# FFN weight stream: new interleaving of narrow and wide steps, and split, earlier loading of the second wide block's weight sums

A Trainium2 kernel in Tile, reviewed for correctness before it was run.

## The reference

~~~python
import jax, jax.numpy as jnp
from jax import lax
import numpy as np
D_MODEL = 1024
BATCH = 1
SEQ = 256
DEPTH = 2
D_FF = 2816
FFN_RESID = 0.5
EPS = 1e-6
GM_WIDTH = 512
GM_GROUPS = 4
GM_GROUP_DIM = GM_WIDTH // GM_GROUPS
GM_CHUNK = 128
MLA_HEADS = 8
MLA_Q_RANK = 384
MLA_KV_RANK = 256
MLA_NOPE = 64
MLA_ROPE = 32
MLA_QK_DIM = MLA_NOPE + MLA_ROPE
MLA_V = 64
MLA_WIDTH = MLA_HEADS * MLA_V
ROPE_THETA = 10000.0
Q_BLOCK = 128
SSD_HEADS = 8
SSD_HEAD_DIM = 64
SSD_INNER = SSD_HEADS * SSD_HEAD_DIM
SSD_GROUPS = 2
SSD_STATE = 128
SSD_CONV = 4
SSD_CHUNK = 128
SSD_CONV_DIM = SSD_INNER + 2 * SSD_GROUPS * SSD_STATE
N_BRANCH = 3
BRANCH_WIDTH = 512
IN_WIDTHS = (2 * GM_WIDTH, MLA_Q_RANK, MLA_KV_RANK, MLA_ROPE, SSD_INNER, SSD_CONV_DIM, SSD_HEADS, N_BRANCH * D_MODEL)
IN_COLS = sum(IN_WIDTHS)
IN_OFFSETS = tuple(int(v) for v in np.cumsum(IN_WIDTHS)[:-1])
kernel_name = 'hybrid_gmlp_mla_ssd_macaron'
def rms_norm(x, gain):
    xf = x.astype(jnp.float32)
    y = xf * lax.rsqrt(jnp.mean(xf * xf, axis=-1, keepdims=True) + EPS)
    return (y * gain.astype(jnp.float32)).astype(x.dtype)
def swiglu_ffn(h, w_in, w_out):
    gate, up = jnp.split(h @ w_in, 2, axis=-1)
    return (jax.nn.silu(gate) * up) @ w_out
def apply_rope(x, cos, sin):
    x1, x2 = jnp.split(x, 2, axis=-1)
    return jnp.concatenate([x1 * cos - x2 * sin, x2 * cos + x1 * sin], axis=-1)
def gmlp_mixer(uv, v_gain, w_s, b_s):
    bsz, s, _ = uv.shape
    u, v = jnp.split(jax.nn.gelu(uv, approximate=False), 2, axis=-1)
    v = rms_norm(v, v_gain).reshape(bsz, s // GM_CHUNK, GM_CHUNK, GM_GROUPS, GM_GROUP_DIM)
    causal = jnp.tril(jnp.ones((GM_CHUNK, GM_CHUNK), dtype=bool))
    w = jnp.where(causal[None], w_s, 0.0).astype(v.dtype)
    sp = jnp.einsum('gts,bcsgd->bctgd', w, v) + b_s.T[:, :, None].astype(v.dtype)
    return u * sp.reshape(bsz, s, GM_WIDTH)
def blocked_causal_attention(q, k, v):
    bsz, s, nh, dqk = q.shape
    dv = v.shape[-1]
    nb = s // Q_BLOCK
    scale = dqk ** -0.5
    qb = q.reshape(bsz, nb, Q_BLOCK, nh, dqk).transpose(1, 0, 3, 2, 4)
    kt = k.transpose(0, 2, 1, 3)
    vt = v.transpose(0, 2, 1, 3)
    kpos = jnp.arange(s)
    def one_block(args):
        qi, i = args
        sc = jnp.einsum('bhqd,bhkd->bhqk', qi, kt, preferred_element_type=jnp.float32) * scale
        qpos = i * Q_BLOCK + jnp.arange(Q_BLOCK)
        sc = jnp.where(kpos[None, :] <= qpos[:, None], sc, -jnp.inf)
        p = jax.nn.softmax(sc, axis=-1).astype(vt.dtype)
        return jnp.einsum('bhqk,bhkd->bhqd', p, vt)
    out = lax.map(one_block, (qb, jnp.arange(nb)))
    return out.transpose(1, 0, 3, 2, 4).reshape(bsz, s, nh * dv)
def mla_mixer(c_q, c_kv, k_rope, cos, sin, q_norm, kv_norm, w_uq, w_ukv, q_gain, k_gain):
    bsz, s, _ = c_q.shape
    q = (rms_norm(c_q, q_norm) @ w_uq).reshape(bsz, s, MLA_HEADS, MLA_QK_DIM)
    kv = (rms_norm(c_kv, kv_norm) @ w_ukv).reshape(bsz, s, MLA_HEADS, MLA_NOPE + MLA_V)
    k_nope, v = jnp.split(kv, [MLA_NOPE], axis=-1)
    k_pe = jnp.broadcast_to(k_rope[:, :, None, :], (bsz, s, MLA_HEADS, MLA_ROPE))
    k = jnp.concatenate([k_nope, k_pe], axis=-1)
    q = rms_norm(q, q_gain)
    k = rms_norm(k, k_gain)
    q = jnp.concatenate([q[..., :MLA_NOPE], apply_rope(q[..., MLA_NOPE:], cos, sin)], axis=-1)
    k = jnp.concatenate([k[..., :MLA_NOPE], apply_rope(k[..., MLA_NOPE:], cos, sin)], axis=-1)
    return blocked_causal_attention(q, k, v)
def segsum(a):
    t = a.shape[-1]
    idx = jnp.arange(t)
    ax = jnp.where(idx[:, None] > idx[None, :], a[..., :, None], 0.0)
    ss = jnp.cumsum(ax, axis=-2)
    return jnp.where(idx[:, None] >= idx[None, :], ss, -jnp.inf)
def ssd_scan(xs, dt, a_log, b_in, c_in):
    bsz, s, nh, hp = xs.shape
    ng, ns = b_in.shape[2], b_in.shape[3]
    nr = nh // ng
    nc = s // SSD_CHUNK
    a = -jnp.exp(a_log.astype(jnp.float32))
    da = (dt * a).reshape(bsz, nc, SSD_CHUNK, ng, nr).transpose(0, 3, 4, 1, 2)
    xdt = (xs * dt[..., None].astype(xs.dtype)).reshape(bsz, nc, SSD_CHUNK, ng, nr, hp)
    bc = b_in.reshape(bsz, nc, SSD_CHUNK, ng, ns)
    cc = c_in.reshape(bsz, nc, SSD_CHUNK, ng, ns)
    cs = jnp.cumsum(da, axis=-1)
    dt_ = xs.dtype
    lmat = jnp.exp(segsum(da)).astype(dt_)
    cb = jnp.einsum('bclgn,bcsgn->bgcls', cc, bc)
    y_diag = jnp.einsum('bgrcls,bcsgrp->bclgrp', cb[:, :, None] * lmat, xdt)
    decay_states = jnp.exp(cs[..., -1:] - cs).astype(dt_)
    states = jnp.einsum('bclgn,bgrcl,bclgrp->bcgrpn', bc, decay_states, xdt)
    chunk_tot = jnp.pad(cs[..., -1], ((0, 0), (0, 0), (0, 0), (1, 0)))
    decay_chunk = jnp.exp(segsum(chunk_tot)).astype(dt_)
    states0 = jnp.concatenate([jnp.zeros_like(states[:, :1]), states], axis=1)
    new_states = jnp.einsum('bgrzc,bcgrpn->bzgrpn', decay_chunk, states0)
    states_in = new_states[:, :-1]
    y_off = jnp.einsum('bclgn,bcgrpn,bgrcl->bclgrp', cc, states_in, jnp.exp(cs).astype(dt_))
    return (y_diag + y_off).reshape(bsz, s, nh, hp)
def ssd_mixer(z, xbc, dt_raw, conv_w, conv_b, dt_bias, a_log, d_skip, norm_gain):
    bsz, s, _ = xbc.shape
    xbc = lax.conv_general_dilated(xbc, conv_w[:, None, :].astype(xbc.dtype), (1,), [(SSD_CONV - 1, 0)],
                                   dimension_numbers=('NWC', 'WIO', 'NWC'), feature_group_count=SSD_CONV_DIM)
    xbc = jax.nn.silu(xbc + conv_b.astype(xbc.dtype))
    xs, b_in, c_in = jnp.split(xbc, [SSD_INNER, SSD_INNER + SSD_GROUPS * SSD_STATE], axis=-1)
    xs = xs.reshape(bsz, s, SSD_HEADS, SSD_HEAD_DIM)
    b_in = b_in.reshape(bsz, s, SSD_GROUPS, SSD_STATE)
    c_in = c_in.reshape(bsz, s, SSD_GROUPS, SSD_STATE)
    dt = jax.nn.softplus(dt_raw.astype(jnp.float32) + dt_bias.astype(jnp.float32))
    y = ssd_scan(xs, dt, a_log, b_in, c_in) + xs * d_skip[:, None].astype(xs.dtype)
    y = y.reshape(bsz, s, SSD_INNER) * jax.nn.silu(z)
    y = rms_norm(y.reshape(bsz, s, SSD_GROUPS, SSD_INNER // SSD_GROUPS), norm_gain.reshape(SSD_GROUPS, -1))
    return y.reshape(bsz, s, SSD_INNER)
def setup_inputs(seed: int = 0) -> dict:
    key = jax.random.key(seed)
    ks = jax.random.split(key, 32)
    f32 = jnp.float32
    def nrm(k, shape, scale):
        return jax.random.normal(k, shape, f32) * scale
    def gain(k, shape):
        return 1.0 + 0.05 * jax.random.normal(k, shape, f32)
    L = DEPTH
    x = jax.random.normal(ks[0], (BATCH, SEQ, D_MODEL), f32)
    offsets = jax.random.randint(ks[1], (BATCH, 1), 0, SEQ, dtype=jnp.int32)
    positions = offsets + jnp.arange(SEQ, dtype=jnp.int32)[None, :]
    dt0 = jnp.exp(jax.random.uniform(ks[2], (L, SSD_HEADS), f32, np.log(1e-3), np.log(1e-1)))
    return {
        'x': x,
        'positions': positions,
        'ffn1_norm': gain(ks[3], (L, D_MODEL)),
        'ffn1_w_in': nrm(ks[4], (L, D_MODEL, 2 * D_FF), D_MODEL ** -0.5),
        'ffn1_w_out': nrm(ks[5], (L, D_FF, D_MODEL), D_FF ** -0.5),
        'mix_norm': gain(ks[6], (L, D_MODEL)),
        'w_in': nrm(ks[7], (L, D_MODEL, IN_COLS), D_MODEL ** -0.5),
        'gm_v_norm': gain(ks[8], (L, GM_WIDTH)),
        'gm_w_s': nrm(ks[9], (L, GM_GROUPS, GM_CHUNK, GM_CHUNK), 0.5 * GM_CHUNK ** -0.5),
        'gm_b_s': 1.0 + 0.1 * jax.random.normal(ks[10], (L, GM_GROUPS, GM_CHUNK), f32),
        'mla_q_norm': gain(ks[11], (L, MLA_Q_RANK)),
        'mla_kv_norm': gain(ks[12], (L, MLA_KV_RANK)),
        'mla_w_uq': nrm(ks[13], (L, MLA_Q_RANK, MLA_HEADS * MLA_QK_DIM), MLA_Q_RANK ** -0.5),
        'mla_w_ukv': nrm(ks[14], (L, MLA_KV_RANK, MLA_HEADS * (MLA_NOPE + MLA_V)), MLA_KV_RANK ** -0.5),
        'mla_q_gain': gain(ks[15], (L, MLA_QK_DIM)),
        'mla_k_gain': gain(ks[16], (L, MLA_QK_DIM)),
        'ssd_conv_w': nrm(ks[17], (L, SSD_CONV, SSD_CONV_DIM), SSD_CONV ** -0.5),
        'ssd_conv_b': nrm(ks[18], (L, SSD_CONV_DIM), 0.02),
        'ssd_dt_bias': dt0 + jnp.log(-jnp.expm1(-dt0)),
        'ssd_a_log': jnp.log(jax.random.uniform(ks[19], (L, SSD_HEADS), f32, 1.0, 16.0)),
        'ssd_d': 1.0 + 0.1 * jax.random.normal(ks[20], (L, SSD_HEADS), f32),
        'ssd_norm': gain(ks[21], (L, SSD_INNER)),
        'w_branch': nrm(ks[22], (L, N_BRANCH, BRANCH_WIDTH, D_MODEL), BRANCH_WIDTH ** -0.5),
        'w_out': nrm(ks[23], (L, D_MODEL, D_MODEL), D_MODEL ** -0.5),
        'ffn2_norm': gain(ks[24], (L, D_MODEL)),
        'ffn2_w_in': nrm(ks[25], (L, D_MODEL, 2 * D_FF), D_MODEL ** -0.5),
        'ffn2_w_out': nrm(ks[26], (L, D_FF, D_MODEL), D_FF ** -0.5),
    }
def reference(x, positions, ffn1_norm, ffn1_w_in, ffn1_w_out, mix_norm, w_in, gm_v_norm, gm_w_s, gm_b_s,
              mla_q_norm, mla_kv_norm, mla_w_uq, mla_w_ukv, mla_q_gain, mla_k_gain,
              ssd_conv_w, ssd_conv_b, ssd_dt_bias, ssd_a_log, ssd_d, ssd_norm,
              w_branch, w_out, ffn2_norm, ffn2_w_in, ffn2_w_out):
    bsz, s, _ = x.shape
    inv_freq = 1.0 / (ROPE_THETA ** (jnp.arange(0, MLA_ROPE, 2, dtype=jnp.float32) / MLA_ROPE))
    ang = positions.astype(jnp.float32)[..., None] * inv_freq
    cos = jnp.cos(ang)[:, :, None, :].astype(x.dtype)
    sin = jnp.sin(ang)[:, :, None, :].astype(x.dtype)
    for l in range(DEPTH):
        x = x + FFN_RESID * swiglu_ffn(rms_norm(x, ffn1_norm[l]), ffn1_w_in[l], ffn1_w_out[l])
        h = rms_norm(x, mix_norm[l])
        uv, c_q, c_kv, k_rope, z, xbc, dt_raw, gates = jnp.split(h @ w_in[l], IN_OFFSETS, axis=-1)
        y_a = gmlp_mixer(uv, gm_v_norm[l], gm_w_s[l], gm_b_s[l])
        y_b = mla_mixer(c_q, c_kv, k_rope, cos, sin, mla_q_norm[l], mla_kv_norm[l], mla_w_uq[l], mla_w_ukv[l],
                        mla_q_gain[l], mla_k_gain[l])
        y_c = ssd_mixer(z, xbc, dt_raw, ssd_conv_w[l], ssd_conv_b[l], ssd_dt_bias[l], ssd_a_log[l], ssd_d[l],
                        ssd_norm[l])
        g = jax.nn.sigmoid(gates).reshape(bsz, s, N_BRANCH, D_MODEL)
        merged = (g[:, :, 0] * (y_a @ w_branch[l, 0])
                  + g[:, :, 1] * (y_b @ w_branch[l, 1])
                  + g[:, :, 2] * (y_c @ w_branch[l, 2]))
        x = x + merged @ w_out[l]
        x = x + FFN_RESID * swiglu_ffn(rms_norm(x, ffn2_norm[l]), ffn2_w_in[l], ffn2_w_out[l])
    return x
_drawn_inputs = setup_inputs
def setup_inputs(seed=0):
    import zlib
    import numpy as np
    out = dict(_drawn_inputs(seed))
    spreads = {}
    factors = {'gm_v_norm': 8.0,
     'mla_q_norm': 8.0,
     'mla_kv_norm': 6.302,
     'mla_q_gain': 8.0,
     'mla_k_gain': 8.0,
     'ssd_conv_b': 3.197}
    for name, (base, spread) in spreads.items():
        noise = np.random.default_rng([zlib.crc32(name.encode()), seed]).standard_normal(out[name].shape)
        drawn = base * np.exp(spread * noise) if base else spread * noise
        out[name] = __import__('jax').numpy.asarray(drawn.astype(out[name].dtype))
    for name, factor in factors.items():
        out[name] = (out[name] * factor).astype(out[name].dtype)
    return out
~~~

## The kernel before

This version passed the check below.

Parts that the change does not touch are left out, as marked.

~~~python
import math
from contextlib import ExitStack
import numpy as np
import concourse.bass as bass
import concourse.tile as tile
from concourse import mybir
from concourse._compat import with_exitstack
F32 = mybir.dt.float32
F32R = mybir.dt.float32r
BF16 = mybir.dt.bfloat16
I32 = mybir.dt.int32
AF = mybir.ActivationFunctionType
ALU = mybir.AluOpType
AX = mybir.AxisListType
PSUM = bass.MemoryType.PSUM
P = 128
DEPTH = 2
SEQ = 256
D = 1024
KD = D // P
HD = D // 2
DFF = 2816
KF = DFF // P
EPS = 1e-6
FFN_RESID = 0.5
H = 8
NOPE, ROPE, QK, DV = 64, 32, 96, 64
O_U, O_V, O_CQ, O_CKV, O_KR, O_Z, O_XBC, O_DT, O_G = 0, 512, 1024, 1408, 1664, 1696, 2208, 3232, 3240
VW = 276
def _mix_blocks():
    first = [O_XBC + P * i for i in range(8)]
    mid = [O_CQ + P * i for i in range(3)] + [O_CKV + P * i for i in range(2)]
    mid += [O_Z + P * i for i in range(4)] + [O_U + P * i for i in range(4)]
    gates = [O_G + D * i + HD * h for h in range(2) for i in range(3)]
    return first, mid, gates
NARROW = 7
WIDE = 2
def _ffn_order(key):
    narrow = [("n", g, c) for g in range(NARROW) for c in range(4)]
    if key == (0, 0):
        lead, gaps = 12, [[2, 1, 1, 1, 1, 1, 1]] * 2
    else:
        lead, gaps = 4, [[2] * 7, [2, 1, 1, 2, 1, 1, 2]]
    order, narrow = narrow[:lead], narrow[lead:]
    for j in range(WIDE):
        for names, n in zip((("b11", "b12"), ("t1",), ("t2",), ("t3",), ("b22",), ("b21",), ("t4",)), gaps[j]):
            order += [(name, j, c) for name in names for c in range(2)]
            order += narrow[:n]
            narrow = narrow[n:]
    assert not narrow
    return order
SUMS = ("t1", "t2", "t3", "t4")
def _plan():
    widths, units, at = [], [], {}
    def ffn(key):
        for e in _ffn_order(key):
            if e[0] not in SUMS:
                at[key, e] = len(widths)
                widths.append(1024)
            if e[0] != "b12":
                i = at[key, ("b11", *e[1:])] if e[0] == "t2" else at.get((key, e))
                units.append((e[0], (key, e), i))
        for _ in range(KF):
            units.append(("n", None, len(widths)))
# ... lines 65 to 74 left out
MID_PAIRS = [(0, 2), (2, 4), (4, 5), (5, 7), (7, 9), (9, 11), (11, 13)]
OUT_ORDER = [(0, 0), (0, 1), (1, 0), (0, 2), (0, 3), (1, 1), (1, 2), (1, 3)]
SUB_MAX = 1024
WARM = 24
@with_exitstack
def tile_trunk(ctx, tc, wst, xtok, xT, pos, pcol, prow, wsT, cst, out):
    nc = tc.nc
    act, dve, pool, pe = nc.scalar, nc.vector, nc.gpsimd, nc.tensor
    cp = ctx.enter_context(tc.tile_pool(name="cp", bufs=1))
    wp = ctx.enter_context(tc.tile_pool(name="wp", bufs=3))
    bp = ctx.enter_context(tc.tile_pool(name="bp", bufs=1))
    tp = ctx.enter_context(tc.tile_pool(name="tp", bufs=2))
    acc = ctx.enter_context(tc.tile_pool(name="acc", bufs=4, space=PSUM))
    mxp = ctx.enter_context(tc.tile_pool(name="mxp", bufs=4, space=PSUM))
    widths, units, chunk_at = _plan()
    starts, o = [], 0
    for w in widths:
        starts.append(o)
        o += P * w
    st = {"load": 0, "split": 0, "use": 0}
    raws, splits = {}, {}
    AHEAD = 3
    def pieces(i):
        return ((0, 512), (512, 1024)) if i == 0 else ((0, widths[i]),)
    def source(i):
        return wst[starts[i] : starts[i] + P * widths[i]].rearrange("(p n) -> p n", p=P)
    def load(n):
        while st["load"] < min(n, len(units)):
            u = st["load"]
            i = units[u][2]
            if i is not None:
                r = wp.tile([P, SUB_MAX], F32, name="raw", tag="raw", bufs=5)
                for a, b in pieces(i):
                    nc.sync.dma_start(out=r[:, a:b], in_=source(i)[:, a:b])
                raws[u] = r
            st["load"] += 1
    sums = {}
    def load_sums(key, j, behind=None):
        if j == 0:
            xs = [bp.tile([P, SUB_MAX], F32, name="xsum", tag=t) for t in ("vg", "zt")]
            sums[key, "y"] = bp.tile([P, 2, SUB_MAX], F32, name="ysum", tag="xbc")
        else:
            both = bp.tile([P, 2, SUB_MAX], F32, name="xsum", tag="big12b")
            xs = [both[:, c] for c in range(2)]
        for c in range(2):
            sums[key, "t1", j, c], sums[key, "t3", j, c] = xs[c], sums[key, "y"][:, c]
            if behind is not None:
                for t in (xs[c], sums[key, "y"][:, c])[: 2 - j]:
                    pool.tensor_copy(t[:, 0:1], behind)
        for name, base in (("t1", "b11"), ("t3", "b22")):
            for c in range(2):
                pool.dma_start(out=sums[key, name, j, c], in_=source(chunk_at[key, (base, j, c)]))
        for name in ("t1", "t3"):
            for c in range(2):
                pool.dma_start(out=sums[key, name, j, c], in_=source(chunk_at[key, ("b12", j, c)]), accum_op=ALU.add)
    def parts_of(r, cuts):
        hi = wp.tile([P, SUB_MAX], F32R, name="whi", tag="whi", bufs=4)
        lo = wp.tile([P, SUB_MAX], F32R, name="wlo", tag="wlo", bufs=4)
        for a, b in cuts:
            act.copy(hi[:, a:b], r[:, a:b])
            dve.tensor_tensor(lo[:, a:b], r[:, a:b], hi[:, a:b].bitcast(F32), ALU.subtract)
        return hi, lo
    def split(u):
        load(u + 1)
        kind, key, i = units[u]
        with tc.high_priority():
            if kind == "n":
                splits[u] = parts_of(raws.pop(u), pieces(i))
                return
            key, (_, j, c) = key
            full = ((0, SUB_MAX),)
            t = sums[key, "t1", j, c]
            if kind[0] == "b":
                r = raws.pop(u)
                splits[u] = parts_of(r, full)
                if kind == "b21":
                    dve.tensor_tensor(t, t, r, ALU.add)
            elif kind == "t3":
                splits[u] = parts_of(sums[key, "t3", j, c], full)
            else:
                if kind == "t2":
                    dve.tensor_tensor(t, sums[key, "t3", j, c], raws.pop(u), ALU.add)
                splits[u] = parts_of(t, full)
    def prefetch(n):
# ... lines 159 to 175 left out
    idle = cp.tile([P, 256], BF16, name="idle")
    dve.memset(idle, 0.0)
    nothing = cp.tile([P, 2], F32, name="nothing")
    pool.memset(nothing, 0.0)
    act.activation(nothing[:, 0:1], nothing[:, 1:2], AF.Silu)
    warm = mxp.tile([P, 256], F32, name="warm", tag="mx")
    for _ in range(WARM):
        pe.matmul(warm, lhsT=idle[:, :P], rhs=idle, start=True, stop=True)
    ident = cp.tile([P, P], F32, name="ident")
    nc.scalar.dma_start(out=ident, in_=cst[:, 0:P])
    pc = cp.tile([P, DEPTH, 81], F32, name="pc")
    nc.scalar.dma_start(out=pc, in_=pcol)
    x = cp.tile([P, 2, D], F32, name="x")
# ... lines 189 to 193 left out
    cs = cp.tile([P, 784], F32, name="cs")
# ... lines 195 to 197 left out
    mh32 = cp.tile([P, 32], F32, name="mhalf")
    pool.memset(mh32, -0.5)
    mhalf = mh32[:, 0:16]
    upr = cp.tile([P, P], F32R, name="upr")
    posi = cp.tile([P, 2], I32, name="posi")
    posf = cp.tile([P, 2], F32, name="posf")
    ang = cp.tile([P, 2, 16], F32, name="ang")
    rot = cp.tile([P, 2, 2, 16], F32, name="rot")
    ki = cp.tile([P, 2, 16], I32, name="ki")
    kf = cp.tile([P, 2, 16], F32, name="kf")
    cosb, sinb = rot[:, 0], rot[:, 1]
    def tables():
        nc.sync.dma_start(out=cs, in_=cst[:, P:])
        nc.scalar.dma_start(out=posi, in_=pos)
        pool.tensor_copy(upr, upper)
        pool.tensor_copy(posf, posi)
        for b in range(2):
            dve.tensor_scalar(ang[:, b], invf, posf[:, b : b + 1], None, ALU.mult)
# ... lines 216 to 229 left out
    def mix_params(l):
        row = bp.tile([P, 720], F32, name="row", tag="row")
        nc.sync.dma_start(out=row, in_=prow[:, l])
        ws = bp.tile([P, 4, P], F32, name="ws", tag="ws")
        nc.sync.dma_start(out=ws, in_=wsT[:, l])
        pool.affine_select(
            out=ws, in_=ws, pattern=[[0, 4], [1, P]], compare_op=ALU.is_ge, fill=0.0, base=0, channel_multiplier=-1
        )
        return row, ws
    def rsqrt_cols(ss, n, dim, name):
        m = tp.tile([P, n], F32, name=f"ms_{name}", tag=f"ms{n}")
        dve.tensor_scalar(m, ss, 1.0 / dim, EPS, ALU.mult, ALU.add)
        r = tp.tile([P, n], F32, name=f"rs_{name}", tag=f"rs{n}")
        pool.tensor_tensor(r, m, mhalf[:, :n], ALU.pow)
        return r
    def spread(cols, name):
        rep = tp.tile([P, 2, P], F32, name=f"rep_{name}", tag="rep")
        dve.tensor_copy(rep, cols.unsqueeze(2).broadcast_to([P, 2, P]))
        ps = mxp.tile([P, 2, P], F32, name=f"spr_{name}", tag="mx")
# ... lines 249 to 253 left out
    class Norm:
        def __init__(self, gain, full=None):
            self.gain = gain
            self.full = bp.tile([P, KD, SEQ], F32, name="xgf", tag=full) if full else None
            self.hl = bp.tile([P, KD, 2, SEQ], F32R, name="xg", tag="xg")
            self.ss = tp.tile([P, 2, 2], F32, name="nss", tag="nss")
# ... lines 260 to 263 left out
        def keep(self, j, src):
            if self.full is not None:
                act.activation(self.full[:, j], src, AF.Copy, scale=self.gain[:, j : j + 1])
        def turn(self, h, ns=range(2)):
            kept = []
            for n in ns:
                ps = mxp.tile([P, 2, SEQ], F32, name="ps_x", tag="mx")
# ... lines 271 to 278 left out
        def squares(self, h):
            for b in range(2):
                sq = tp.tile([P, HD], F32, name="xsq", tag="t")
# ... lines 282 to 285 left out
        def finish(self, rows=False):
            ss = tp.tile([P, 2], F32, name="sscol", tag="ssc")
            dve.tensor_tensor(ss, self.ss[:, :, 0], self.ss[:, :, 1], ALU.add)
            self.rc = rsqrt_cols(ss, 2, D, "x")
            if self.full is not None:
                self.nrc = tp.tile([P, 2], F32, name="nrc", tag="nrc")
                dve.tensor_scalar(self.nrc, self.rc, -1.0, None, ALU.mult)
            if rows:
                sp = spread(self.rc, "x")
                self.R = tp.tile([P, SEQ], F32, name="R", tag="R", bufs=1)
                act.copy(self.R, sp)
    def combined(nrm, n, hi, lo):
        x11, x21 = nrm.full[:, 0:4, 0:P], nrm.full[:, 0:4, P:]
        x12, x22 = nrm.full[:, 4:8, 0:P], nrm.full[:, 4:8, P:]
        if n == 0:
            o = x22
            dve.tensor_tensor(o, x22, x21, ALU.subtract)
        elif n == 1:
            o = x21
            dve.tensor_tensor(o, x11, x21, ALU.subtract)
        elif n == 2:
            o = x11
            dve.scalar_tensor_tensor(o, x22, -1.0, x11, ALU.mult, ALU.subtract)
# ... lines 309 to 320 left out
    def ffn(key, nrm, nxt, last, late, aside=None):
        ready = len(late)
        combine = ready if key != (0, 0) else 7
        parts = [None, None]
        at = bp.tile([P, 2, 2, 256], F32, name="at", tag="ut")
        turns = []
        def turn(f, aa):
            if parts[f // 12] is None:
                parts[f // 12] = bp.tile([P, 12, 2, SEQ], F32R, name=f"a{'ab'[f // 12]}", tag=f"big24{'ab'[f // 12]}")
            pt = mxp.tile([P, 2, SEQ], F32, name="ps_a", tag="mx")
# ... lines 331 to 338 left out
        def summed(t):
            return lambda k: (t[0][:, k], t[1][:, k])
        def product(ps, xs, first):
            for c in range(2):
                hi, lo = next_sub()
                for i in range(2):
                    k, w = 2 * c + i, slice(512 * i, 512 * (i + 1))
                    xhi, xlo = xs(k)
                    mm3x(ps, xhi, xlo, hi[:, w], lo[:, w], first and k == 0, k == 3, again=not first)
        xs = {}
        wide = {}
        def snap(name, tag):
            t = tp.tile([P, 512], F32, name=name, tag=tag, bufs=1 if tag == "ss" else 2)
            act.copy(t, wide["A"])
            return t
        def gated(name, gate, b, up):
            s = tp.tile([P, 512], F32, name="sw", tag="t")
            act.activation(s, gate, AF.Silu, scale=nrm.rc[:, b : b + 1])
            dve.scalar_tensor_tensor(up, up, nrm.nrc[:, b : b + 1], s, ALU.mult, ALU.mult)
        def wide_step(kind, j):
            if kind == "b11":
                wide["A"] = acc.tile([P, 512], F32, name="ps_wa", tag="acc")
                product(wide["A"], plain(0, 0), True)
                wide["m"] = snap("m1", "ss")
            elif kind == "t1":
                wide["D"] = acc.tile([P, 512], F32, name="ps_wd", tag="acc")
                product(wide["D"], summed(xs[0]), True)
            elif kind == "t2":
                product(wide["A"], summed(xs[2]), False)
                wide["u"] = snap("u2", "xp")
            elif kind == "t3":
                product(wide["A"], summed(xs[1]), False)
                wide["v"] = snap("u3", "xp")
                dve.tensor_tensor(wide["v"], wide["v"], wide["D"], ALU.add)
            elif kind == "b22":
                product(wide["D"], summed(xs[3]), False)
                dve.tensor_tensor(wide["u"], wide["u"], wide["D"], ALU.add)
            elif kind == "b21":
                e = mxp.tile([P, 512], F32, name="ps_we", tag="mx")
                product(e, plain(1, 0), True)
                dve.tensor_tensor(wide["m"], wide["m"], e, ALU.add)
                gated("a0", wide["m"], 0, wide["u"])
            else:
                product(wide["A"], plain(1, 1), False)
                gated("a1", wide["A"], 1, wide["v"])
                for n in range(2):
                    s = slice(256 * n, 256 * (n + 1))
                    turns.append((2 * NARROW + 4 * j + 2 * n, [wide["u"][:, s], wide["v"][:, s]]))
        ps = None
        for n, (kind, g, c) in enumerate(_ffn_order(key)):
            if n == 12 and aside:
                aside()
            if kind != "n":
                if kind != "b12" and c == 0:
                    wide_step(kind, g)
                    if kind == "b22" and g == 0:
                        load_sums(key, 1, wide["v"][:, 0:1])
                continue
            if c == 0:
                home, tag = (acc, "acc") if g % 2 == 0 else (mxp, "mx")
                ps = [home.tile([P, 512], F32, name="ps_in", tag=tag) for _ in range(2)]
            hi, lo = next_sub()
            for i in range(2):
                k, w = 2 * c + i, slice(512 * i, 512 * (i + 1))
                for b in range(2):
                    s = halves(b)
                    mm3x(ps[b], hl[:, k, 0, s], hl[:, k, 1, s], hi[:, w], lo[:, w], k == 0, k == KD - 1)
            if n < ready:
                late[n]()
            if n == ready - 1:
                nrm.finish()
                if key == (0, 0):
                    load_sums(key, 0, nrm.rc[:, 0:1])
                big = bp.tile([P, 3, 2, 4, P], F32R, name="xs", tag="big12a")
                spots = [(big[:, m, 0], big[:, m, 1]) for m in range(3)]
                spots.append([tp.tile([P, 4, P], F32R, name="xs", tag="prob") for _ in range(2)])
            elif n in (combine, combine + 1):
                for m in (0, 1) if n == combine else (2, 3):
                    xs[m] = combined(nrm, m, *spots[m])
            turn_all()
            if c == 3:
                aa = []
                for b in range(2):
                    rcb = nrm.rc[:, b : b + 1]
                    s = tp.tile([P, 256], F32, name="s", tag="s")
                    act.activation(s, ps[b][:, 0:256], AF.Silu, scale=rcb)
                    a = at[:, g % 2, b]
                    dve.scalar_tensor_tensor(a, ps[b][:, 256:512], rcb, s, ALU.mult, ALU.mult)
                    aa.append(a)
                turns.append((2 * g, aa))
        ahl = [parts[f // 12][:, f % 12] if parts[f // 12] is not None else None for f in range(KF)]
        for h in range(2):
            hs = slice(HD * h, HD * (h + 1))
            ps = [acc.tile([P, HD], F32, name="ps_out", tag="acc") for _ in range(2)]
            f = 0
            for c in range(KF // 2):
                hi, lo = next_sub()
                for i in range(2):
                    w = slice(512 * i, 512 * (i + 1))
                    for b in range(2):
                        s = halves(b)
                        mm3x(ps[b], ahl[f][:, 0, s], ahl[f][:, 1, s], hi[:, w], lo[:, w], f == 0, f == KF - 1)
                    f += 1
                if h == 0 and c == 0:
                    turn_all()
                if h == 1 and c == 0 and not last:
                    nxt.add(0)
                if h == 1 and c == 4 and key[1] == 1 and not last:
                    load_sums((key[0] + 1, 0), 0, None)
            for b in range(2):
                dve.scalar_tensor_tensor(x[:, b, hs], ps[b], FFN_RESID, x[:, b, hs], ALU.mult, ALU.add)
                if last:
                    nc.scalar.dma_start(out=out[:, b, hs], in_=x[:, b, hs])
        return None if last else [lambda: nxt.add(1)]
    def mix(l, nrm, nxt, late, row, ws):
        col = pc[:, l]
        qn, kvn = col[:, 24:27], col[:, 27:29]
        cw = col[:, 29:61].rearrange("p (b i) -> p b i", i=4)
        cb_, sn, dsk, gv = col[:, 61:69], col[:, 69:73], col[:, 73:77], col[:, 77:81]
        qg, kg, dtb, alog = row[:, 0:96], row[:, 96:192], row[:, 192:200], row[:, 200:208]
        bs = row[:, 208:720].rearrange("p (g t) -> p g t", g=4)
        def blocks(n=2):
            ps = acc.tile([P, 2, SEQ], F32, name="ps_in", tag="acc")
            for half in range(n):
                hi, lo = next_sub()
                for k in range(KD):
                    s = slice(P * k, P * (k + 1))
                    mm3(ps[:, half], hi[:, s], lo[:, s], nrm.hl[:, k], k == 0, k == KD - 1)
            return ps
        xbc = bp.tile([P, 8, SEQ], F32, name="xbc", tag="xbc")
        for i in range(4):
            if i == 0:
                pss = [acc.tile([P, SEQ], F32, name="ps_in", tag="acc") for _ in range(2)]
                subs = [next_sub() for _ in range(2)]
                for part in range(2):
# ... lines 474 to 477 left out
                    if part == 0:
                        late[0]()
                        nrm.finish(True)
                        R = nrm.R
# ... lines 482 to 484 left out
            xp = tp.tile([P, 2, SEQ + 4], F32, name="xp", tag="xp")
            pool.memset(xp[:, :, 0:3], 0.0)
            if i == 0:
                for b in range(2):
# ... lines 489 to 491 left out
            for b in range(2):
                f = 2 * i + b
                o = xbc[:, f]
                act.activation(o, xp[:, b, 3 : SEQ + 3], AF.Identity, scale=cw[:, f, 3:4], bias=cb_[:, f : f + 1])
                for w in range(3):
                    dve.scalar_tensor_tensor(o, xp[:, b, w : w + SEQ], cw[:, f, w : w + 1], o, ALU.mult, ALU.add)
        for i in range(2):
            act.activation(xbc[:, 4 * i : 4 * i + 4], xbc[:, 4 * i : 4 * i + 4], AF.Silu)
        xsT, bT, cT = xbc[:, 0:4], xbc[:, 4:6], xbc[:, 6:8]
        vg = bp.tile([P, 2, 512], F32, name="vg", tag="vg")
        kd = tp.tile([P, 2, 40], F32, name="kd", tag="kd", bufs=1)
        for half in range(2):
            pst = [acc.tile([P, VW], F32, name="ps_v", tag="acc") for _ in range(2)]
# ... lines 505 to 512 left out
            for b in range(2):
                rcb = nrm.rc[:, b : b + 1]
                if half == 0:
                    act.activation(vg[:, b, 0:VW], pst[b], AF.Copy, scale=rcb)
                else:
                    act.activation(vg[:, b, VW:512], pst[b][:, 0 : 512 - VW], AF.Copy, scale=rcb)
                    dve.tensor_scalar(kd[:, b], pst[b][:, 512 - VW :], rcb, None, ALU.mult)
        y_hl = bp.tile([P, 12, 2, SEQ], F32R, name="yhl", tag="big24b")
        def ssd(zt):
            x_ = tp.tile([P, 2, 8], F32, name="dx", tag="dx", bufs=1)
            dve.tensor_tensor(x_, kd[:, :, 32:40], dtb.unsqueeze(1).broadcast_to([P, 2, 8]), ALU.add)
            e = tp.tile([P, 2, 8], F32, name="de", tag="de", bufs=1)
            dve.scalar_tensor_tensor(e, x_, -1.0, x_, ALU.mult, ALU.max)
            act.activation(e, e, AF.Exp, scale=-1.0)
            u = tp.tile([P, 2, 8], F32, name="du", tag="du", bufs=1)
# ... lines 528 to 530 left out
            u2 = tp.tile([P, 2, 8], F32, name="du2", tag="du2", bufs=1)
            dve.tensor_tensor(u2, u, u, ALU.mult)
            q = tp.tile([P, 2, 8], F32, name="dq", tag="dq", bufs=1)
# ... lines 534 to 538 left out
            dt = tp.tile([P, 2, 8], F32, name="dt", tag="dt", bufs=1)
            dve.scalar_tensor_tensor(dt, u, 2.0, x_, ALU.mult, ALU.add)
            ea = tp.tile([P, 8], F32, name="ea", tag="ea", bufs=1)
            act.activation(ea, alog, AF.Exp)
            da = tp.tile([P, 2, 8], F32, name="da", tag="da", bufs=1)
            dahi = tp.tile([P, 2, 8], F32R, name="dahi", tag="dahi", bufs=1)
            dalo = tp.tile([P, 2, 8], F32R, name="dalo", tag="dalo", bufs=1)
# ... lines 546 to 549 left out
            sb = bp.tile([P, 6144], F32, name="ssdb", tag="big24a")
# ... lines 551 to 555 left out
            aseg = bp.tile([P, 3, 2, 4, P], F32R, name="aseg", tag="big12b")
            ps = mxp.tile([P, 8], F32, name="ps_s0", tag="mx")
            pe.matmul(ps, lhsT=upper, rhs=da[:, 0], start=True, stop=True)
            dec = tp.tile([P, 8], F32, name="dec", tag="dec", bufs=1)
            act.activation(dec, ps, AF.Exp)
            rep = tp.tile([P, 512], F32, name="rep_da", tag="t")
            pool.tensor_copy(rep.rearrange("p (h d) -> p h d", h=8), da[:, 1].unsqueeze(2).broadcast_to([P, 8, 64]))
            ps = mxp.tile([P, 4, P], F32, name="ps_c1", tag="mx")
            for f in range(4):
# ... lines 565 to 567 left out
            for b in range(2):
                for hh in range(2):
                    hs = slice(4 * hh, 4 * hh + 4)
                    a = aseg[:, (2 * b + hh) % 3]
                    for n, (eng, d) in enumerate(((dve, dahi), (pool, dalo))):
                        eng.tensor_tensor(
                            a[:, n], tri.unsqueeze(1).broadcast_to([P, 4, P]),
                            d[:, b, hs].bitcast(F32).unsqueeze(2).broadcast_to([P, 4, P]), ALU.mult,
                        )
                    ps = mxp.tile([P, 4, P], F32, name="ps_sg", tag="mx")
# ... lines 578 to 581 left out
            for g in range(2):
                ps = mxp.tile([P, 384], F32, name="ps_cb", tag="mx")
# ... lines 584 to 591 left out
            for b in range(2):
                ps = mxp.tile([P, 512], F32, name="ps_xs", tag="mx")
# ... lines 594 to 611 left out
            ps = mxp.tile([P, 4, P], F32, name="ps_off", tag="mx")
            for f in range(4):
                pe.matmul(ps[:, f], lhsT=xdec[:, P * f : P * (f + 1)], rhs=cbm[:, f // 2, 256:384], start=True, stop=True)
            dve.tensor_tensor(off, off, ps, ALU.mult)
            while not done["z"]:
                yield
            act.activation(zt, zt, AF.Silu)
            yield
            for f in range(4):
                ps = mxp.tile([P, SEQ], F32, name="ps_y", tag="mx")
# ... lines 622 to 629 left out
                t = tp.tile([P, SEQ], F32, name="yt", tag="s")
                dve.scalar_tensor_tensor(t, xsT[:, f], dsk[:, f : f + 1], ps, ALU.mult, ALU.add)
                dve.tensor_tensor(t[:, P:], t[:, P:], off[:, f], ALU.add)
                dve.tensor_tensor(zt[:, f], zt[:, f], t, ALU.mult)
                yield
            y = zt
            sq = sb[:, 0:1024].rearrange("p (g i t) -> p g i t", g=2, i=2)
            act.activation(sb[:, 0:1024].rearrange("p (f t) -> p f t", f=4), y, AF.Square)
            pool.tensor_tensor(sq[:, :, 0], sq[:, :, 0], sq[:, :, 1], ALU.add)
            yield
            ps = mxp.tile([P, 4], F32, name="ps_yss", tag="mx")
# ... lines 641 to 651 left out
            act.copy(y_hl[:, 8:12, 0], y)
            pool.tensor_tensor(y_hl[:, 8:12, 1], y, y_hl[:, 8:12, 0].bitcast(F32), ALU.subtract)
            yield
        def gmlp(ut):
            act.activation(vg, vg, AF.Gelu)
            act.activation(ut, ut, AF.Gelu)
            ss = tp.tile([P, 2], F32, name="vss", tag="vss", bufs=1)
            for b in range(2):
                sq = tp.tile([P, 512], F32, name="vsq", tag="t")
                act.activation(sq, vg[:, b], AF.Square, accum_out=ss[:, b : b + 1])
            r = rsqrt_cols(ss, 2, 512, "v")
            for b in range(2):
                dve.tensor_scalar(vg[:, b], vg[:, b], r[:, b : b + 1], None, ALU.mult)
            yield
            for gp in range(2):
                ps = mxp.tile([P, 2, SEQ], F32, name="ps_sp", tag="mx")
                for i in range(2):
                    g = 2 * gp + i
                    for b in range(2):
                        pe.matmul(
                            ps[:, i, P * b : P * (b + 1)], lhsT=vg[:, b, P * g : P * (g + 1)], rhs=ws[:, g],
                            start=True, stop=True,
                        )
                t = tp.tile([P, 2, SEQ], F32, name="ya", tag="t")
# ... lines 676 to 687 left out
        css = tp.tile([P, 2, SEQ], F32, name="css", tag="ss", bufs=1)
        zt = bp.tile([P, 4, SEQ], F32, name="zt", tag="zt")
        ut = bp.tile([P, 4, SEQ], F32, name="ut", tag="ut")
        done = {"z": False}
        chi, clo = y_hl[:, 0:5, 0], y_hl[:, 0:5, 1]
        work = [ssd(zt)]
        def pump(n):
            while work and n > 0:
                try:
                    next(work[0])
# ... lines 698 to 700 left out
        def c_norm():
            ps = mxp.tile([P, 4], F32, name="ps_css", tag="mx")
# ... lines 703 to 706 left out
            m = tp.tile([P, 4], F32, name="ms_c", tag="ms4")
            dve.tensor_scalar(m[:, 0:2], ps[:, 0:2], 1.0 / 384, EPS, ALU.mult, ALU.add)
            dve.tensor_scalar(m[:, 2:4], ps[:, 2:4], 1.0 / 256, EPS, ALU.mult, ALU.add)
            r = tp.tile([P, 4], F32, name="rs_c", tag="rsc", bufs=1)
            pool.tensor_tensor(r, m, mhalf[:, :4], ALU.pow)
            return r
        for n, (a, b) in enumerate(MID_PAIRS):
            ps = blocks(b - a)[:, : b - a]
            Rn = R2[:, : b - a]
            if n < 3:
                cr = tp.tile([P, 2, SEQ], F32, name="craw", tag="t")
                dve.tensor_tensor(cr[:, : b - a], ps, Rn, ALU.mult)
                for k in range(a, b):
# ... lines 720 to 726 left out
                    else:
                        sq = tp.tile([P, SEQ], F32, name="csq", tag="sq")
                        act.activation(sq, c, AF.Square)
                        pool.tensor_tensor(to, to, sq, ALU.add)
            else:
                dve.tensor_tensor(zt[:, a - 5 : b - 5] if n < 5 else ut[:, a - 9 : b - 9], ps, Rn, ALU.mult)
            if n == 2:
                rc = c_norm()
            done["z"] = n >= 4
            pump((2, 3, 3, 3, 3, 4, 3)[n])
        big = bp.tile([P, 2, 2, H, QK], F32, name="qk", tag="big12a")
        q, kk = big[:, 0], big[:, 1]
        mb = bp.tile([P, 3072], F32, name="mlab", tag="big12b")
        v = mb[:, 0:1024].rearrange("p (b f) -> p b f", b=2)
        scr = mb[:, 1024:2560]
        psq = [[acc.tile([P, 384], F32, name="ps_q", tag="acc") for _ in range(2)] for _ in range(2)]
# ... lines 743 to 749 left out
        for b in range(2):
            for i in range(2):
                o = q[:, b, 4 * i : 4 * i + 4].rearrange("p h d -> p (h d)")
                if i == 0:
                    act.activation(o, psq[b][i], AF.Copy, scale=rc[:, b : b + 1])
                else:
                    dve.tensor_scalar(o, psq[b][i], rc[:, b : b + 1], None, ALU.mult)
        pump(4)
        psk = [[acc.tile([P, 512], F32, name="ps_kv", tag="acc") for _ in range(2)] for _ in range(2)]
# ... lines 759 to 765 left out
        for b in range(2):
            r = rc[:, 2 + b : 3 + b]
            act.activation(kk[:, b, :, 0:NOPE], psk[b][0].rearrange("p (h d) -> p h d", h=H), AF.Copy, scale=r)
            dve.tensor_scalar(v[:, b], psk[b][1], r, None, ALU.mult)
        def mla():
            stt = tp.tile([P, 2, 2, H], F32, name="stt", tag="stt", bufs=1)
# ... lines 772 to 774 left out
            krs = tp.tile([P, 2, 32], F32, name="krs", tag="krs", bufs=1)
            dve.tensor_tensor(krs, kd[:, :, 0:32], kd[:, :, 0:32], ALU.mult)
            kr2 = tp.tile([P, 2], F32, name="kr2", tag="kr2", bufs=1)
# ... lines 778 to 788 left out
            rs = tp.tile([P, 2, 2, H], F32, name="rs_qk", tag="rsqk", bufs=1)
            pool.tensor_tensor(rs.rearrange("p n b h -> p (n b h)"), stt.rearrange("p n b h -> p (n b h)"), mh32, ALU.pow)
            sc, rk = rs[:, 0], rs[:, 1]
            yield
            gg = tp.tile([P, NOPE], F32, name="gg", tag="gg", bufs=1)
            dve.tensor_tensor(gg, qg[:, 0:NOPE], kg[:, 0:NOPE], ALU.mult)
            rg = tp.tile([P, 2, 2, 2, 2, 16], F32, name="rg", tag="rg", bufs=1)
# ... lines 796 to 803 left out
            tmp = tp.tile([P, 2, 16], F32, name="krt", tag="krt", bufs=1)
# ... lines 805 to 819 left out
            for b in range(2):
                eng = dve if b == 0 else pool
                eng.tensor_tensor(q[:, b, :, 0:NOPE], q[:, b, :, 0:NOPE], gg.unsqueeze(1).broadcast_to([P, H, NOPE]), ALU.mult)
            yield
# ... lines 824 to 838 left out
            def pairs(row):
                for hp in (row, row + 2):
# ... lines 841 to 843 left out
                    for i, h in enumerate(heads):
                        pt = mxp.tile([P, 512], F32, name="ps_t", tag="mx")
# ... lines 846 to 849 left out
                        t = pair[0][i] if row else tp.tile([P, 2 * SEQ + 8], F32, name="qkT", tag="xp")
# ... lines 851 to 853 left out
                    mx = tp.tile([P, 2, 2], F32, name="mx", tag="nm")
                    prob = pair[1] if row else [tp.tile([P, 384], F32, name="prob", tag="prob") for _ in heads]
                    for i, h in enumerate(heads):
                        qT, kT = qkT[i][0:QK, 0:256], qkT[i][0:QK, 256:512]
                        ps = mxp.tile([P, 384], F32, name="ps_s", tag="mx")
# ... lines 859 to 865 left out
                    nb = tp.tile([P, 2, 2], F32, name="nb", tag="nb")
                    dve.scalar_tensor_tensor(nb, mx, -1.0, sc[:, :, 2 * hp : 2 * hp + 2], ALU.mult, ALU.mult)
                    yield True
                    sm = tp.tile([P, 2, 2], F32, name="sm", tag="sm")
# ... lines 870 to 875 left out
                    rv = tp.tile([P, 2, 2], F32, name="rv", tag="rv")
# ... lines 877 to 882 left out
                    for i in range(2):
                        pp = mxp.tile([P, 384], F32, name="ps_p", tag="mx")
                        for c in range(3):
                            pe.transpose(pp[:, P * c : P * (c + 1)], prob[i][:, P * c : P * (c + 1)], ident)
                        t = tp.tile([P, 384], F32, name="pT", tag="pT")
# ... lines 888 to 890 left out
                    pso = mxp.tile([P, SEQ], F32, name="ps_o", tag="mx")
# ... lines 892 to 901 left out
            def spare():
                return [bp.tile([P, SUB_MAX], F32, name="pair", tag=t) for t in ("zt", "vg")]
# ... lines 904 to 910 left out
        work.append(prep)
        while work[0] is not prep:
            pump(1)
        sig = bp.tile([P, 2, 2, 3, HD], F32, name="sig", tag="big24a")
        n = 0
        for h in range(2):
            for i in range(3):
                ps = [acc.tile([P, HD], F32, name="ps_g", tag="acc") for _ in range(2)]
# ... lines 919 to 927 left out
                for b in range(2):
                    rcb = nrm.rc[:, b : b + 1]
                    if b == 0:
                        act.activation(sig[:, h, b, i], ps[b], AF.Copy, scale=rcb)
# ... lines 932 to 934 left out
        m = bp.tile([P, 2, D], F32, name="merged", tag="xbc")
        parts = [bp.tile([P, 4, 2, SEQ], F32R, name=f"m{i}", tag=f"big12{i}") for i in "ab"]
        def turn(h):
            for n in range(2):
                pt = mxp.tile([P, 2, SEQ], F32, name="ps_m", tag="mx")
# ... lines 940 to 942 left out
        for h in range(2):
            hs = slice(HD * h, HD * (h + 1))
            for n, br in enumerate((0, 2, 1)):
                ps = [acc.tile([P, HD], F32, name="ps_br", tag="acc") for _ in range(2)]
# ... lines 947 to 953 left out
                if n == 0:
                    for b in range(2):
                        act.activation(sig[:, h, b], sig[:, h, b], AF.Sigmoid)
                if n == 1 and h == 1:
                    turn(0)
                for b in range(2):
                    if n == 0:
                        dve.tensor_tensor(m[:, b, hs], ps[b], sig[:, h, b, br], ALU.mult)
                    else:
                        t = tp.tile([P, HD], F32, name="t", tag="t")
# ... lines 964 to 966 left out
        for h, c in OUT_ORDER:
            hs = slice(HD * h, HD * (h + 1))
            if c == 0:
                ps[h] = [acc.tile([P, HD], F32, name="ps_out", tag="acc") for _ in range(2)]
# ... lines 971 to 981 left out
            if (h, c) == (1, 1):
                nxt.add(0)
                load_sums((l, 1), 0)
        return [lambda: nxt.add(1)]
    nrm = Norm(pc[:, 0, 0:8], "big24b")
# ... lines 987 to 994 left out
    for l in range(DEPTH):
# ... lines 996 to 1005 left out
        last = l == DEPTH - 1
        nxt = None if last else Norm(pc[:, l + 1, 0:8], "big12b")
        late = ffn((l, 1), nrm, nxt, last, late)
        nrm = nxt
# ... lines 1010 to 1012 left out
def _stream(i):
    first, mid, gates = _mix_blocks()
    parts = []
    def put(chunk):
        parts.append(np.ascontiguousarray(chunk).ravel())
    def wide(w, cols, step=2):
        c = w[:, cols].reshape(-1, step, P, len(cols)).transpose(0, 2, 1, 3)
        for n in range(c.shape[0]):
            put(c[n])
    def ffn(key, w_in, w_out):
        for kind, g, c in _ffn_order(key):
            if kind == "n":
                gate, rows = np.arange(256 * g, 256 * (g + 1)), slice(256 * c, 256 * (c + 1))
                cols = np.concatenate([gate, DFF + gate])
            elif kind[0] == "b":
                r = HD * (int(kind[1]) - 1) + 256 * c
                o = 256 * NARROW + 512 * g + DFF * (int(kind[2]) - 1)
                rows, cols = slice(r, r + 256), np.arange(o, o + 512)
            else:
                continue
            wide(w_in[rows], cols)
        for h in range(2):
            wide(w_out, np.arange(HD * h, HD * (h + 1)))
    for l in range(DEPTH):
        ffn((l, 0), i["ffn1_w_in"][l], i["ffn1_w_out"][l])
# ... lines 1038 to 1053 left out
        for o in gates:
            wide(w, np.arange(o, o + HD))
        for h in range(2):
            for b in (0, 2, 1):
                wide(i["w_branch"][l, b], np.arange(HD * h, HD * (h + 1)))
        for h, c in OUT_ORDER:
            wide(i["w_out"][l][256 * c : 256 * (c + 1)], np.arange(HD * h, HD * (h + 1)))
        ffn((l, 1), i["ffn2_w_in"][l], i["ffn2_w_out"][l])
    return np.concatenate(parts)
# ... lines 1063 to 1082 left out
def kernel(**inputs):
# ... lines 1084 to 1099 left out
    args = [nc.dram_tensor(k, a.shape, mybir.dt.from_np(a.dtype), kind="ExternalInput").ap() for k, a in arrays.items()]
    args.append(nc.dram_tensor("out_x", (P, 2, D), F32, kind="ExternalOutput").ap())
# ... lines 1102 to 1107 left out
~~~

## The change

The change rebalances how narrow FFN units are placed between the steps of the two seven-product wide blocks, so that the PE has work while sums and splits are prepared. `load_sums` now takes the names of the sums it should load. The second block's `t1` sums start right after the first block's `b11` product, and its `t3` sums follow after `b22` in a fresh `ysum` tile. Small GpSimd copies from `wide["m"]` and `wide["v"]` hold those transfers back until the chosen points.

~~~diff
--- before.py
+++ after.py
@@ -37,11 +37,11 @@
 WIDE = 2
 def _ffn_order(key):
     narrow = [("n", g, c) for g in range(NARROW) for c in range(4)]
     if key == (0, 0):
-        lead, gaps = 12, [[2, 1, 1, 1, 1, 1, 1]] * 2
+        lead, gaps = 10, [[2, 1, 1, 2, 2, 2, 1], [1] * 7]
     else:
-        lead, gaps = 4, [[2] * 7, [2, 1, 1, 2, 1, 1, 2]]
+        lead, gaps = 4, [[2, 1, 2, 2, 3, 3, 1], [2, 1, 1, 2, 1, 1, 2]]
     order, narrow = narrow[:lead], narrow[lead:]
     for j in range(WIDE):
         for names, n in zip((("b11", "b12"), ("t1",), ("t2",), ("t3",), ("b22",), ("b21",), ("t4",)), gaps[j]):
             order += [(name, j, c) for name in names for c in range(2)]
@@ -108,26 +108,32 @@
                     nc.sync.dma_start(out=r[:, a:b], in_=source(i)[:, a:b])
                 raws[u] = r
             st["load"] += 1
     sums = {}
-    def load_sums(key, j, behind=None):
-        if j == 0:
-            xs = [bp.tile([P, SUB_MAX], F32, name="xsum", tag=t) for t in ("vg", "zt")]
-            sums[key, "y"] = bp.tile([P, 2, SUB_MAX], F32, name="ysum", tag="xbc")
-        else:
-            both = bp.tile([P, 2, SUB_MAX], F32, name="xsum", tag="big12b")
-            xs = [both[:, c] for c in range(2)]
-        for c in range(2):
-            sums[key, "t1", j, c], sums[key, "t3", j, c] = xs[c], sums[key, "y"][:, c]
-            if behind is not None:
-                for t in (xs[c], sums[key, "y"][:, c])[: 2 - j]:
-                    pool.tensor_copy(t[:, 0:1], behind)
-        for name, base in (("t1", "b11"), ("t3", "b22")):
+    def load_sums(key, j, names=("t1", "t3"), behind=None):
+        for name in names:
+            if name == "t3":
+                y = bp.tile([P, 2, SUB_MAX], F32, name="ysum", tag="xbc")
+                ts = [y[:, c] for c in range(2)]
+            elif j == 0:
+                ts = [bp.tile([P, SUB_MAX], F32, name="xsum", tag=t) for t in ("vg", "zt")]
+            else:
+                both = bp.tile([P, 2, SUB_MAX], F32, name="xsum", tag="big12b")
+                ts = [both[:, c] for c in range(2)]
             for c in range(2):
-                pool.dma_start(out=sums[key, name, j, c], in_=source(chunk_at[key, (base, j, c)]))
-        for name in ("t1", "t3"):
-            for c in range(2):
-                pool.dma_start(out=sums[key, name, j, c], in_=source(chunk_at[key, ("b12", j, c)]), accum_op=ALU.add)
+                sums[key, name, j, c] = ts[c]
+                if behind is not None:
+                    pool.tensor_copy(ts[c][:, 0:1], behind)
+        for base in (0, 1):
+            for name in names:
+                for c in range(2):
+                    if base == 0:
+                        b = "b11" if name == "t1" else "b22"
+                        pool.dma_start(out=sums[key, name, j, c], in_=source(chunk_at[key, (b, j, c)]))
+                    else:
+                        pool.dma_start(
+                            out=sums[key, name, j, c], in_=source(chunk_at[key, ("b12", j, c)]), accum_op=ALU.add
+                        )
     def parts_of(r, cuts):
         hi = wp.tile([P, SUB_MAX], F32R, name="whi", tag="whi", bufs=4)
         lo = wp.tile([P, SUB_MAX], F32R, name="wlo", tag="wlo", bufs=4)
         for a, b in cuts:
@@ -390,10 +396,12 @@
                 aside()
             if kind != "n":
                 if kind != "b12" and c == 0:
                     wide_step(kind, g)
+                    if kind == "b11" and g == 0:
+                        load_sums(key, 1, ("t1",), wide["m"][:, 0:1])
                     if kind == "b22" and g == 0:
-                        load_sums(key, 1, wide["v"][:, 0:1])
+                        load_sums(key, 1, ("t3",), wide["v"][:, 0:1])
                 continue
             if c == 0:
                 home, tag = (acc, "acc") if g % 2 == 0 else (mxp, "mx")
                 ps = [home.tile([P, 512], F32, name="ps_in", tag=tag) for _ in range(2)]
@@ -407,9 +415,9 @@
                 late[n]()
             if n == ready - 1:
                 nrm.finish()
                 if key == (0, 0):
-                    load_sums(key, 0, nrm.rc[:, 0:1])
+                    load_sums(key, 0, behind=nrm.rc[:, 0:1])
                 big = bp.tile([P, 3, 2, 4, P], F32R, name="xs", tag="big12a")
                 spots = [(big[:, m, 0], big[:, m, 1]) for m in range(3)]
                 spots.append([tp.tile([P, 4, P], F32R, name="xs", tag="prob") for _ in range(2)])
             elif n in (combine, combine + 1):
@@ -443,9 +451,9 @@
                     turn_all()
                 if h == 1 and c == 0 and not last:
                     nxt.add(0)
                 if h == 1 and c == 4 and key[1] == 1 and not last:
-                    load_sums((key[0] + 1, 0), 0, None)
+                    load_sums((key[0] + 1, 0), 0)
             for b in range(2):
                 dve.scalar_tensor_tensor(x[:, b, hs], ps[b], FFN_RESID, x[:, b, hs], ALU.mult, ALU.add)
                 if last:
                     nc.scalar.dma_start(out=out[:, b, hs], in_=x[:, b, hs])
~~~

## The check

The check is the build for the chip, then a run in the instruction-level simulator with its race detector on. The run must end, and the outputs must be finite and agree with the reference within bounds. The ways it can end:

A. it passes
B. a data race: two accesses to the same memory (SBUF, PSUM or DRAM) that nothing orders, a PSUM bank conflict among them
C. a semaphore race: a wait that different increments can meet, or an increment or clear that is not ordered with a wait and can change what the wait sees
D. deadlock or hang: instructions wait on each other for ever, whether the build finds the cycle, the simulator stops, or the run times out
E. NaN or inf turns up in an output or on the way
F. wrong values: finite, but they differ from the reference by more than the check allows
G. a read of memory that was never written or still holds another tile's data, or an access out of bounds
H. the build refuses the kernel: no space, an operand or instruction that the hardware rules do not allow, or a check of the builder such as low-precision accumulation
I. the chip stops the program with an error

## The review, before the run

**Unit counts and stream layout.** There are 7·4 = 28 narrow units.
- For key (0,0) the plan is 10 + (2+1+1+2+2+2+1) + 7 = 28.
- For the other keys it is 4 + (2+1+2+2+3+3+1) + (2+1+1+2+1+1+2) = 4+14+10 = 28, so `assert not narrow` holds.
- `_plan` and `_stream` both walk `_ffn_order`, so host chunks and device offsets move together. `product` still takes exactly two subs per wide step.

**Events keyed on n.** With lead 10, n = 0..9 are narrow. `combine = 7` uses n = 7 and 8, and `ready-1` must lie below 7, so all of these land on narrow entries. `if n == 12 and aside` now meets a `b12` entry, but it is tested before the `continue`, so `aside` still runs. For the other keys `ready` is 1 and combine uses n = 1 and 2, inside lead 4.

**Dictionary order against early splits.** `split` reads `sums[key, "t1", j, c]` for every wide unit, `b11` included. In (0,0) `b11` is now unit 10. Even if a use of unit u splits through u+3, unit 10 is split no earlier than n = 7, and `load_sums(key, 0, ...)` ran by n = 6. For j=1, `t1` is registered at `b11` of j=0 and `t3` at `b22` of j=0, both well before `b11` of j=1. No KeyError follows.

**`big12b` (one slot), the place deserving the least trust.** The `both` tile is now first written after `b11` instead of after `b22`. In ffn (1,0) its predecessor is `nrm.full`, created by `Norm(pc[:, l + 1, 0:8], "big12b")`. Its last write from `late[0]` is at n = 0. The `combined` calls that read it and overwrite it in place are at n = 1 and 2. `b11` is at n = 4. Products read `xs`, which lives in `big12a` and `prob`, so every access to `full` precedes the new tile's first write. In ffn (0,1), `nxt.full` is first written by `nxt.add(0)` in the output half, after the last `t4` split.

**`xbc` (one slot).** The j=1 `ysum` is now a new tile. The old one is read only by the `t2` and `t3` splits of j=0, all emitted before the `b22` product returns. No access to the old tile comes after the new tile's first write, so the release is satisfiable and orders the reuse.

**DMA ordering.** For each sum the base load is emitted before the accumulate into the same bytes, and the gate copy precedes both. The Trainium skill's DMA page says queue order alone does not order such transfers. Tile's dependencies on the overlapping bytes supply the waits, as in the passing version. `behind` is written before it is read: `m` by `snap` in `b11`, `v` in `t3`. The later DVE update of `m` in `b21` gets a write-after-read wait.

**PSUM slots.**
- `acc` has 4. The worst case is A, D and two even-group `ps` tiles, exactly 4: g=2 after `t2` in the other keys, and g=6 after `t3` of j=1 in (0,0). The previous even group is always finished by then.
- `mx` has 4. The worst case is two odd-group tiles plus `e` or one transpose tile, which makes 3.
- A and D each keep their own bank while narrow groups interleave, so no start flag clears their accumulation.

**SBUF scratch.** `xp` has two slots for `u` and `v`. At least one narrow step follows `t4` of j=0 in both plans and calls `turn_all` before `t2` of j=1 needs a slot. `ss` has one slot, and j=0's `m` is finished at `b21`. `parts[1]` exists before `ahl` is built, because wide turns start at f = 14. No tag grows.

**Calls and numerics.** The visible call sites match the new signature, including the two that rely on `behind=None`. The products, signs and accumulation order of each output are unchanged, so values should match the earlier version.

The remaining risk is a `big12b` use or a further caller in the omitted lines.

A 0.93, B 0.01, C 0.005, D 0.025, E 0.002, F 0.01, G 0.008, H 0.008, I 0.002

Forecast: A

## The result

The version passed the check. It also gave the right result on a Trainium2 chip.

## Which parts matter

Each of these was run through the same check:

- the change without its part at lines 41 to 43 (from `lead, gaps = 12, [[2, 1, 1, 1, 1, 1, 1]] * 2`) of the kernel before: passed the check

## Why

The version passed the check and gave the right result on the chip. The change without its part at lines 41 to 43, so the old unit order with the new `load_sums`, also passed. What follows about the holding mechanism is read from the code.

**The early `t1` load.** For j=1 it goes into `both`, tag `big12b`. The j=0 sums it could disturb lie elsewhere: `t1` in `vg` and `zt`, `t3` in `xbc`.

In ffn (1,0) the slot was held by `nrm.full`, created as `Norm(pc[:, l + 1, 0:8], "big12b")`. Here `ready` is 1, so `late[0]` runs at n = 0 and `combined` at n = 1 and 2. `b11` is entry 4. The holder's visible accesses therefore come first in code order and the new tile's first write comes later. The products that go through `summed` read `xs`, in `big12a` and `prob`; the body of `plain` is not printed.

**The `t3` load.** It stays at `b22`, and this placement matters. The j=0 sum is last read when `t2` and `t3` are split, before the `b22` product. `load_sums(key, 1, ("t3",), wide["v"][:, 0:1])` follows that product, so the single `xbc` slot can change tiles. Suppose the old shared `sums[key, "y"]` had been kept and both names loaded at `b11`. The j=1 data would then stand ahead of the j=0 reads in code order, and finite wrong sums would be the likely outcome (not run).

**The gate copies.** `wide["m"]` is written by `snap` inside the `b11` step, and `load_sums` is called after that step. The `b21` add overwrites `m` on the Vector engine, so it must wait for the GpSimd copy. Apart from earlier work in the GpSimd queue, that copy waits for `snap` and the release of `big12b`, both earlier in code. No cycle shows in the printed code, and the check found none.

**Base and accumulate transfers.** The loop `for base in (0, 1)` emits every base load of a call before its accumulating load into the same bytes. The Trainium skill, page "DMA: Bandwidth & Descriptors", says that a shared queue does not order two such transfers and that the first one's semaphore must be awaited. Tile derives that wait from the overlapping tile. Exchanging the two values of `base` would make the accumulating load read bytes that the base load had not filled, and let the plain load replace its result (not run).

**The unit order.** Both plans place 28 narrow units. In (0,0), `combine` is 7, so entries 7 and 8 must be narrow; `lead` 10 gives 0 to 9. With `lead` 8 and two more units in the gaps to keep 28, entry 8 would be `b11`, the `continue` would skip the second `combined` pair, and `xs[2]` would be missing at `t2` (not run). Entry 12 is now a `b12` entry, but `if n == 12 and aside` is tested before `continue`.

**PSUM slots.** For the other keys, g = 2 opens after `t2`, giving A, D and two group tiles: four of four in `acc`. In (0,0), g = 6 opens after `t3` of j=1, again four. Groups 0 and 4 have finished by then. `e` comes from `mx`.

**Call sites.** `behind` moved from third to fourth place. The (0,0) call became `behind=nrm.rc[:, 0:1]`, and the call ending in `None` lost that argument. Left positional, either value would have landed in `names` (not run).

The evidence does not settle how much slack each place has. The new order with the old `load_sums` was not run. The bodies of `next_sub`, `prefetch` and parts of `Norm` are not visible, so how far the splits run ahead is not shown beyond `AHEAD = 3`.

## On a chip

On silicon, by the skill's DMA page, only the completion semaphore orders an accumulating DMA after an earlier transfer's writes. Here the right result on a Trainium2 chip was reported as well; how many runs stand behind it is not shown.

## The review in hindsight

The forecast was right. The deciding step was following each moved transfer to the last reader of the slot it takes: "every access to `full` precedes the new tile's first write" for `big12b`, and the remark that the old `xbc` tile is read only by the `t2` and `t3` splits. Those two facts show why `t1` can move to `b11` while `t3` stays at `b22`.

Working out the entry numbers also paid off. It showed that `lead` 10 keeps entries 7 and 8 narrow and that entry 12 becomes a `b12` entry without losing `aside`. The PSUM count named the two tightest moments, and both recount to four of four.

One small gap remains. For ffn (0,1), the review treats the tile that follows `both` in `big12b`, but not the one before it, and it does not name the one before it for (1,1) either. The visible predecessor is the second of the `parts` tiles in `mix`, made with `tag=f"big12{i}"`. It belongs to the merge and output section of `mix`, which stands before that ffn in code order. Naming it would have completed the history of what precedes `both` in the slot.

## What to carry to other kernels

When a prefetch is moved earlier, list for each target slot the last access, read or write, to the previous tile in code order, and check that the new first write still comes after it; if only some targets allow the move, split the prefetch as here. When steps are interleaved anew, recount every event tied to a step index and recount PSUM slots at each point where a group opens. For a plain load followed by an accumulating DMA into the same bytes, look for a wait between them, since the skill's DMA page says the queue gives no such order.
